# A change to a kernel

A Trainium2 kernel in Tile for eight cores. Each change is traced through the code before it is run; then its result is given, and at the end why.

## The inputs

From the reference program:

~~~python
D_MODEL = 1024
BATCH = 1
SEQ = 1024
DEPTH = 1
CHUNK = 64
A_HEADS = 8
A_DK = 128
A_DV = 128
A_CONV = 4
A_W = A_HEADS * A_DV
B_HEADS = 16
B_DH = 64
B_W = B_HEADS * B_DH
B_PREV_CHUNKS = 8
B_MAX_REL = 256
B_REL_SIZE = CHUNK - 1 + B_MAX_REL + 1
D_FF = 2816
FFN_CONV = 3
N_BRANCHES = 2
IN_SPLITS = (3 * A_W, 4 * A_W, 4 * A_W + A_HEADS, 4 * A_W + 2 * A_HEADS,
             4 * A_W + 2 * A_HEADS + B_W, 4 * A_W + 2 * A_HEADS + 2 * B_W,
             4 * A_W + 2 * A_HEADS + 3 * B_W)
IN_COLS = 4 * A_W + 2 * A_HEADS + 3 * B_W + N_BRANCHES * D_MODEL
DEEPNORM_ALPHA = (2.0 * DEPTH) ** 0.25
DEEPNORM_BETA = (8.0 * DEPTH) ** -0.25
LN_EPS = 1e-5
RMS_EPS = 1e-6
L2_EPS = 1e-6
NEG_INF = -1e30
kernel_name = "hybrid_deltanet_bandattn_convffn_deepnorm_adaln"
~~~

The reference program's inputs, by name, type and shape, before any split over the cores:

~~~text
x: bfloat16 [1, 1024, 1024]
c: bfloat16 [1, 1024]
w_ada: bfloat16 [1, 1024, 6144]
b_ada: bfloat16 [1, 6144]
w_in: bfloat16 [1, 1024, 9232]
b_gate: bfloat16 [1, 2048]
conv_a: bfloat16 [1, 4, 3072]
a_log: bfloat16 [1, 8]
dt_bias: bfloat16 [1, 8]
norm_a: bfloat16 [1, 128]
rel_bias: bfloat16 [1, 16, 320]
w_branch_a: bfloat16 [1, 1024, 1024]
w_branch_b: bfloat16 [1, 1024, 1024]
w_o: bfloat16 [1, 1024, 1024]
ln1_g: bfloat16 [1, 1024]
ln1_b: bfloat16 [1, 1024]
w_up: bfloat16 [1, 1024, 5632]
conv_ffn: bfloat16 [1, 3, 5632]
b_conv_ffn: bfloat16 [1, 5632]
w_down: bfloat16 [1, 2816, 1024]
ln2_g: bfloat16 [1, 1024]
ln2_b: bfloat16 [1, 1024]
~~~

## The kernel

This version passes the check below. Parts that the changes do not touch are left out, as marked.

~~~python
import math
import numpy as np
import ml_dtypes
from contextlib import ExitStack
from concourse import mybir, bass
from concourse.libnrt import PhysicalAddress
from concourse.replica_groups import get_dma_mask_from_physical, logical_to_physical_core_id
BF = mybir.dt.bfloat16
F32 = mybir.dt.float32
AF = mybir.ActivationFunctionType
OP = mybir.AluOpType
RG = [list(range(8))]
ALL = ("core_a", "core_b", "hbm")
ALPHA2 = math.sqrt(2.0)
FT = (128, 128, 96)
def input_shard_spec():
    return {
        "rel_bias": (None, ALL, None),
        "a_log": (None, ALL),
        "dt_bias": (None, ALL),
    }
def _consts():
# ... lines 23 to 33 left out
    cf = np.concatenate([(p <= f).astype(np.float32), np.ones((128, 128), np.float32)], axis=1).astype(np.float32)
    cs = (np.arange(48)[:, None] % 16 == np.arange(16)[None, :]).astype(ml_dtypes.bfloat16)
    return cb, cf, cs
def kernel(tc, ins, outs):
    nc = tc.nc
    out = outs[0]
    PE, V, A, G, SP = nc.tensor, nc.vector, nc.scalar, nc.gpsimd, nc.sync
    mm = PE.matmul
    cb_np, cf_np, cs_np = _consts()
    cs_d = nc.inline_tensor(cs_np, name="const_s")
    cb_d = nc.inline_tensor(cb_np, name="const_b")
    cf_d = nc.inline_tensor(cf_np, name="const_f")
    pid = nc.sync.partition_id()
    es = ExitStack()
    with es:
        per = es.enter_context(tc.sbuf_pool(name="per", bufs=1))
        ms = ExitStack()
        mid = ms.enter_context(tc.sbuf_pool(name="mid", bufs=1))
        dram = es.enter_context(tc.tile_pool(name="dram", bufs=1, space=bass.MemoryType.DRAM))
        ps = es.enter_context(tc.psum_pool(name="ps", bufs=1))
        def pmm(name="mm", dt=F32):
            return ps.tile([128, 512 if dt == F32 else 1024], dt, name=name, tag="mm", bufs=3)
        def pdd(name="d", dt=F32):
            return ps.tile([128, 512 if dt == F32 else 1024], dt, name=name, tag="d", bufs=3)
        def pbig(name="s"):
            return ps.tile([128, 1024], F32, name=name, tag="s", bufs=1)
        vr1 = per.tile([16, 128], BF, name="vr1")
        A.dma_start(out=vr1[0:8, :], in_=ins["c"][0].rearrange("(k p) -> k p", p=128))
        idt = per.tile([128, 128], BF, name="idt")
        A.dma_start(out=idt[:], in_=cb_d[:, 0:128])
        ident = idt[:]
        adaw = per.tile([128, 8, 6, 128], BF, name="adaw", tag="slC")
        wa_v = ins["w_ada"][0].rearrange("(k p) n -> p k n", p=128)
        for m in (0, 1):
            SP.dma_start(out=adaw[:, :, m, :], in_=wa_v[:, :, bass.ds(pid * 128 + m * 1024, 128)])
        SP.dma_start(out=vr1[8:14, :], in_=ins["b_ada"][0].rearrange("(m n) -> m n", m=6)[:, bass.ds(pid * 128, 128)])
        xs = [per.tile([128, 4, 1024], BF, name="xs%d" % h, tag="slA%d" % h) for h in range(2)]
        x_v = ins["x"][0].rearrange("(b p) d -> p b d", p=128)
        for b in range(2):
            SP.dma_start(out=xs[0][:, 2 * b:2 * b + 2, :], in_=x_v[:, 2 * b:2 * b + 2, :])
        al = per.tile([128, 2], BF, name="al")
        SP.dma_start(out=al[:, 0:1], in_=ins["a_log"][0].rearrange("(a b) -> a b", b=1).to_broadcast([128, 1]))
        SP.dma_start(out=al[:, 1:2], in_=ins["dt_bias"][0].rearrange("(a b) -> a b", b=1).to_broadcast([128, 1]))
        rel = per.tile([2, 320], BF, name="rel")
        SP.dma_start(out=rel[:], in_=ins["rel_bias"][0])
        zero = per.tile([128, 128], BF, name="zero")
        V.memset(zero[:], 0.0)
        wps = ps.tile([128, 512], F32, name="wps", tag="s", bufs=1)
        def warm(n):
            for _ in range(n):
                mm(wps[:], zero[:], zero[:].unsqueeze(1).to_broadcast([128, 4, 128]), start=True, stop=True)
        p_ = pdd("vt1p", BF)
        tr_ = PE.transpose(p_[:, 0:14], vr1[0:14, :], idt[0:14, 0:14])
        vc1 = per.tile([128, 14], F32, name="vc1")
        V.tensor_copy(vc1[:], p_[:, 0:14])
        cth = per.tile([128, 8], F32, name="cth")
        A.activation(cth[:], vc1[:, 0:8], AF.Tanh, scale=0.5)
        cT = per.tile([128, 8], BF, name="cT")
        c2 = per.tile([128, 8], F32, name="c2")
        V.scalar_tensor_tensor(c2[:], cth[:], 1.0, vc1[:, 0:8], OP.add, OP.mult)
        V.tensor_scalar(cT[:], c2[:], 0.5, None, OP.mult)
        with tc.issue_after(tr_.ins):
            warm(6)
        def ada(ms, name, gates=()):
            n = len(ms)
            pa = pdd("pa" + name)
            for i, m in enumerate(ms):
                for k in range(8):
                    mm(pa[:, i:i + 1], adaw[:, k, m, :], cT[:, k:k + 1], start=(k == 0), stop=(k == 7))
            my = per.tile([128, n], F32, name="my" + name)
            V.tensor_tensor(my[:], pa[:, 0:n], vc1[:, 8 + ms[0]:8 + ms[0] + n], OP.add)
            for i, m in enumerate(ms):
                if m in (1, 4):
                    V.tensor_scalar(my[:, i:i + 1], my[:, i:i + 1], 1.0, None, OP.add)
            for g_ in gates:
                V.tensor_copy(g_, my[0:1, 0:1])
            al_ = per.tile([128, 8, n], F32, name="all" + name)
            with tc.collective(replica_groups=RG, shared_outs=[al_[:]], sems=1) as cc:
                inc = cc.remote_dma_broadcast_einops(al_[:], my[:], remote_sem=cc.sems[0], repeat="R p f -> S p R f")
                cc.wait_inc(cc.sems[0], inc, acquire=[al_[:]])
            return al_
        wi_all = [per.tile([128, 4, 8, 128], BF, name="wi_all%d" % i, tag="slD%d" % i) for i in range(2)]
        mod1 = ada((0, 1), "a", [wi_all[0][0:1, 0, 0, 0:1]])
        wi_v = ins["w_in"][0].rearrange("(k p) n -> p k n", p=128)
        wi = {}
        def load_wi(nm, off):
            wi[nm] = wi_all[len(wi) // 4][:, len(wi) % 4]
            SP.dma_start(out=wi[nm], in_=wi_v[:, :, bass.ds(pid * 128 + off, 128)])
        load_wi("k", 1024)
        vca = per.tile([12, 128], BF, name="vca")
        vr = per.tile([32, 128], BF, name="vr")
        V.memset(vr[:], 0.0)
        SP.dma_start(out=vca[:], in_=ins["conv_a"][0].rearrange("j (s n) -> j s n", s=3)[:, :, bass.ds(pid * 128, 128)])
        for b in range(2):
            SP.dma_start(out=xs[1][:, 2 * b:2 * b + 2, :], in_=x_v[:, 4 + 2 * b:6 + 2 * b, :])
        wba = per.tile([128, 8, 2], BF, name="wba")
# ... lines 130 to 132 left out
        cb = per.tile([128, 11, 128], BF, name="cb")
        SP.dma_start(out=cb[:], in_=cb_d[:, :].rearrange("p (a b) -> p a b", a=11))
        cf = per.tile([128, 2, 128], F32, name="cf")
        SP.dma_start(out=cf[:], in_=cf_d[:, :].rearrange("p (a b) -> p a b", a=2))
        SP.dma_start(out=vr[0:8, :], in_=ins["ln1_g"][0].rearrange("(k p) -> k p", p=128))
        SP.dma_start(out=vr[8:16, :], in_=ins["ln1_b"][0].rearrange("(k p) -> k p", p=128))
        SP.dma_start(out=vr[16:17, :], in_=ins["norm_a"][:, :])
        SP.dma_start(out=vr[17:19, :], in_=ins["b_gate"][0].rearrange("(m n) -> m n", m=2)[:, bass.ds(pid * 128, 128)])
        vrf = per.tile([8, 352], BF, name="vrf")
        SP.dma_start(out=vrf[0:6, :], in_=ins["conv_ffn"][0].rearrange("j (g n) -> j g n", g=2)[:, :, bass.ds(pid * 352, 352)])
        SP.dma_start(out=vrf[6:8, :], in_=ins["b_conv_ffn"][0].rearrange("(g n) -> g n", g=2)[:, bass.ds(pid * 352, 352)])
        cs = per.tile([48, 16], BF, name="cs")
        SP.dma_start(out=cs[:], in_=cs_d[:, :])
        load_wi("v", 2048)
        for m in (2, 3, 4, 5):
            SP.dma_start(out=adaw[:, :, m, :], in_=wa_v[:, :, bass.ds(pid * 128 + m * 1024, 128)])
        for nm, off in (("qb", 4112), ("kb", 5136)):
            load_wi(nm, off)
        wvb = per.tile([128, 8, 128], BF, name="wvb")
        SP.dma_start(out=wvb[:], in_=wi_v[:, :, bass.ds(pid * 128 + 6160, 128)])
        for nm, off in (("z", 3072), ("ga", 7184), ("gb", 8208)):
            load_wi(nm, off)
        ext = mid.tile([2, 768], BF, name="ext", tag="S", bufs=2)
        V.tensor_copy(ext[:, 0:384], rel[:, 319:320].to_broadcast([2, 384]))
        V.tensor_copy(ext[:, 383:703], rel[:, ::-1])
        V.tensor_copy(ext[:, 702:768], rel[:, 0:1].to_broadcast([2, 66]))
        extd = dram.tile([2, 768], BF, name="extd")
        SP.dma_start(out=extd[:], in_=ext[:])
        bias = mid.tile([128, 2, 640], BF, name="bias")
        ebase = extd[:]
        bfls = []
        for h in range(2):
            src = bass.AP(ebase.tensor, ebase.offset + h * 768, [[1, 128], [1, 640]])
            bfl = mid.tile([128, 640], BF, name="bfl", tag="Pm", bufs=2)
            bfls.append(bfl)
            SP.dma_start(out=bfl[:], in_=src)
        xo = per.tile([128, 1024], BF, name="xo")
        SP.dma_start(out=xo[:], in_=ins["x"][0][bass.ds(pid * 128, 128), :])
        hT = per.tile([128, 8, 1024], BF, name="hT", tag="slB")
        warm(6)
        def make_hT(hf):
            for k2 in range(4):
                pt = pmm("xt", BF) if k2 % 2 == 0 else pdd("xt", BF)
                for kk in range(2):
                    for b in range(4):
                        PE.transpose(pt[:, kk * 512 + b * 128:kk * 512 + (b + 1) * 128], xs[hf][:, b, (2 * k2 + kk) * 128:(2 * k2 + kk + 1) * 128], ident)
                for kk in range(2):
                    k = 2 * k2 + kk
                    dst, src = hT[:, k, hf * 512:(hf + 1) * 512], pt[:, kk * 512:(kk + 1) * 512]
                    if k2 % 2 == 0 or (k2 == 3 and kk == 1):
                        V.tensor_scalar(dst, src, mod1[:, k, 1:2], mod1[:, k, 0:1], OP.mult, OP.add)
                    else:
                        A.activation(dst, src, AF.Identity, scale=mod1[:, k, 1:2], bias=mod1[:, k, 0:1])
        last_mm = [None]
        def projh(nm, h, pool_=pmm):
            p_ = pool_("pj" + nm)
            for k in range(8):
                last_mm[0] = mm(p_[:], wi[nm][:, k, :], hT[:, k, h * 512:(h + 1) * 512], start=(k == 0), stop=(k == 7))
            return p_
        def proj(nm):
            for h in range(2):
                yield h, projh(nm, h)
        pre = mid.tile([128, 1027], BF, name="pre", tag="pre", bufs=2)
        V.memset(pre[:, 0:3], 0.0)
        make_hT(0)
        warm(4)
        p_ = projh("k", 0)
        with tc.issue_after(last_mm[0].ins):
            make_hT(1)
        A.copy(pre[:, 3:515], p_[:])
        A.copy(pre[:, 515:1027], projh("k", 1)[:])
        pt = pdd("vtp", BF)
        PE.transpose(pt[:, 0:12], vca[:], idt[0:12, 0:12])
        vcc = per.tile([128, 12], F32, name="vcc")
        V.tensor_copy(vcc[:], pt[:, 0:12])
        dgA = per.tile([128, 12, 128], BF, name="dgA", tag="dg")
        for s_ in (1, 0, 2):
            for j in range(4):
                i = j * 3 + s_
                V.tensor_scalar(dgA[:, i, :], ident, vcc[:, i:i + 1], None, OP.mult)
        raw = {}
        def conv(nm, s, pre):
            y = mid.tile([128, 1024], BF, name="raw" + nm)
            for h in range(2):
                p_ = pmm("cv" + nm)
                for j in range(4):
                    mm(p_[:], dgA[:, j * 3 + s, :], pre[:, j + h * 512:j + h * 512 + 512], start=(j == 0), stop=(j == 3))
                th = mid.tile([128, 512], F32, name="th", tag="thz", bufs=2)
                A.activation(th[:], p_[:], AF.Tanh, scale=0.5)
                V.scalar_tensor_tensor(y[:, h * 512:(h + 1) * 512], th[:], 1.0, p_[:], OP.add, OP.mult)
            raw[nm] = y
        def convproj(nm, s):
            pre = mid.tile([128, 1027], BF, name="pre", tag="pre", bufs=2)
            V.memset(pre[:, 0:3], 0.0)
            for h, p_ in proj(nm):
                A.copy(pre[:, 3 + h * 512:3 + (h + 1) * 512], p_[:])
            conv(nm, s, pre)
        conv("k", 1, pre)
        pba = pdd("pba")
# ... lines 232 to 234 left out
        ba = mid.tile([128, 8, 2], F32, name="ba")
        V.tensor_copy(ba[:].rearrange("p a b -> p (a b)"), pba[:, 0:16])
        sm = mid.tile([128, 40, 8], F32, name="sm")
        NH = mid.tile([128, 8], F32, name="NH")
        V.memset(NH[:], -0.5)
        negea = per.tile([128, 1], F32, name="negea")
        A.activation(negea[:], al[:, 0:1], AF.Exp)
        V.tensor_scalar(negea[:], negea[:], -1.0, None, OP.mult)
        onesb = per.tile([128, 128], BF, name="onesb")
        V.memset(onesb[:], 1.0)
        s_ = lambda i: sm[:, i, :]
        def sumsq(nm, dst, sc, eps):
            sq = mid.tile([128, 1024], BF, name="sq", tag="pre", bufs=2)
            V.tensor_tensor(sq[:], raw[nm][:], raw[nm][:], OP.mult)
            pss = pdd("pss")
            for n in range(8):
                mm(pss[:, n:n + 1], sq[:, n * 128:(n + 1) * 128], onesb[:, 0:1], start=True, stop=True)
            V.tensor_scalar(dst, pss[:, 0:8], sc, eps, OP.mult, OP.add)
        sumsq("k", s_(0), 1.0, 4e-6)
        A.activation(s_(8), ba[:, :, 0], AF.Tanh, scale=0.5)
        V.tensor_scalar(s_(8), s_(8), 0.5, 0.5, OP.mult, OP.add)
        V.tensor_scalar(s_(9), ba[:, :, 1], al[:, 1:2], None, OP.add)
        V.scalar_tensor_tensor(s_(10), s_(9), -1.0, s_(9), OP.mult, OP.max)
        A.activation(s_(11), s_(10), AF.Tanh, scale=0.5)
        V.tensor_scalar(s_(1), s_(8), 1e-18, None, OP.max)
        V.tensor_scalar(s_(2), s_(11), 0.5, 0.5, OP.mult, OP.add)
        A.activation(sm[:, 4:7, :], sm[:, 0:3, :], AF.Ln)
        V.tensor_scalar(s_(12), s_(9), 0.0, None, OP.max)
        V.tensor_tensor(s_(12), s_(12), s_(6), OP.subtract)
        V.tensor_scalar(s_(13), s_(12), negea[:, 0:1], None, OP.mult)
        pg = pdd("pg")
        mm(pg[:, 0:8], cf[:, 0, :], s_(13), start=True, stop=True)
# ... lines 267 to 272 left out
        Lh = mid.tile([128, 3, 2, 8], BF, name="Lh")
# ... lines 274 to 280 left out
        plt = pdd("plt", BF)
        PE.transpose(plt[0:48, 0:128], Lh[:].rearrange("p a b c -> p (a b c)"), ident)
        LT = mid.tile([48, 128], BF, name="LT")
        V.tensor_copy(LT[:], plt[0:48, 0:128])
        A.activation(sm[:, 24:28, :], sm[:, 16:20, :], AF.Exp)
        V.tensor_scalar(s_(28), s_(8), 0.5, None, OP.mult)
        VK = mid.tile([128, 8, 256], BF, name="VK")
        KQ = mid.tile([128, 8, 256], BF, name="KQ")
        qeg = mid.tile([128, 8, 128], BF, name="qeg")
        bc = lambda ap: ap.unsqueeze(2).to_broadcast([128, 8, 128])
        last_row = [None]
        def rowb(p_, a, n, c, last, first=False):
            last_row[0] = mm(p_[:, c * 128:(c + 1) * 128], cs[:, a * 8 + n:a * 8 + n + 1].to_broadcast([48, 128]), LT[:],
               start=first, stop=last, skip_group_check=True)
        def decay(a, mask, gg):
            pd = pdd("pdA")
            mm(pd[:], ident, cb[:, mask, :].unsqueeze(1).to_broadcast([128, 4, 128]), start=True, stop=False, skip_group_check=True)
            for c in range(4):
                rowb(pd, a, gg * 4 + c, c, c == 3)
            E = mid.tile([128, 4, 128], F32, name="E", tag="E", bufs=2)
            for c in range(4):
                n = gg * 4 + c
                A.activation(E[:, c, :], pd[:, c * 128:(c + 1) * 128], AF.Exp, bias=sm[:, 20, n:n + 1])
            return E
        idb4 = ident.unsqueeze(1).to_broadcast([128, 4, 128])
        NL = [per.tile([128, 7, 4, 128], BF, name="NL%d" % gg, tag="slA%d" % gg) for gg in range(2)]
        TT, T = [], []
        for gg in range(2):
# ... lines 309 to 313 left out
            E = decay(0, 8, gg)
            NAT = mid.tile([128, 4, 128], BF, name="NAT", tag="NAT", bufs=2)
            V.scalar_tensor_tensor(NAT[:].rearrange("p a b -> p (a b)"), pG[:], -1.0,
                                   E[:].rearrange("p a b -> p (a b)"), OP.mult, OP.mult)
            for l in range(7):
                eng = V if l < 2 else G
                eng.tensor_tensor(NL[gg][:, l], NAT[:], cb[:, 1 + l, :].unsqueeze(1).to_broadcast([128, 4, 128]), OP.mult)
                if l == 0:
                    tt = mid.tile([128, 4, 128], BF, name="TT%d" % gg)
# ... lines 323 to 327 left out
        wd_v = ins["w_down"][0].rearrange("(R f) n -> f R n", f=352)
        wbr["w_o"] = per.tile([128, 8, 1024], BF, name="w_o", tag="slC")
# ... lines 330 to 332 left out
        for nm in ("w_branch_a", "w_branch_b"):
            wbr[nm] = per.tile([128, 8, 1024], BF, name=nm, tag=nm)
# ... lines 335 to 341 left out
        vc = per.tile([128, 56], F32, name="vc")
        V.tensor_copy(vc[:, 0:48], pt[:, 0:48])
        V.tensor_copy(vc[0:96, 48:56], pt[0:96, 48:56])
        f4 = lambda t_: t_[:].rearrange("p a b -> p (a b)")
        def half(ap, l, o):
            return ap.rearrange("p (a t s) -> p a t s", t=2, s=1 << l)[:, :, o, :]
        def half4(ap, l, o):
            return ap.rearrange("p c (a t s) -> p (c a) t s", t=2, s=1 << l)[:, :, o, :]
        def ps4(p_, l):
            return p_[:, 0:256].rearrange("p (c s) -> p c s", s=1 << l)
        for gg in range(2):
# ... lines 353 to 355 left out
            t_ = mid.tile([128, 4, 128], BF, name="T%d" % gg)
            V.tensor_copy(f4(t_), p_[:, 0:512])
            T.append(t_)
        idf = mid.tile([128, 4, 128], BF, name="idf")
        V.tensor_copy(idf[:], idb4)
        for l in range(1, 7):
            for gg in range(2):
                X = mid.tile([128, 4, 128], BF, name="X", tag="X", bufs=4)
# ... lines 364 to 382 left out
        m2b = per.tile([128, 8, 2], BF, name="m2b")
        V.tensor_scalar(m2b[:, :, 0], mod2[:, :, 0], 1.0 / math.sqrt(ALPHA2), None, OP.mult)
        V.tensor_scalar(m2b[:, :, 1], mod2[:, :, 3], 1.0 / math.sqrt(ALPHA2), None, OP.mult)
        grow = per.tile([128, 2, 1024], BF, name="grow")
        for i in range(2):
            for h in range(2):
                p_ = pmm("pgr")
                for c in range(4):
                    mm(p_[:, c * 128:(c + 1) * 128], m2b[:, h * 4 + c, i:i + 1].to_broadcast([128, 128]), ident, start=True, stop=True)
                A.copy(grow[:, i, h * 512:(h + 1) * 512], p_[:])
        GB2 = per.tile([128, 2, 8], F32, name="GB2")
        V.tensor_tensor(GB2[:, 0, :], vc[:, 0:8], mod2[:, :, 2], OP.mult)
        V.tensor_tensor(GB2[:, 1, :], vc[:, 8:16], mod2[:, :, 2], OP.mult)
        V.tensor_tensor(GB2[:, 1, :], GB2[:, 1, :], mod2[:, :, 1], OP.add)
        for gg in range(2):
# ... lines 398 to 400 left out
            eq = mid.tile([128, 512], F32, name="eq", tag="E", bufs=2)
            A.activation(eq[:], pd[:], AF.Exp)
            V.tensor_tensor(qeg[:, gg * 4:gg * 4 + 4, :].rearrange("p a b -> p (a b)"), raw["q"][:, gg * 512:(gg + 1) * 512], eq[:], OP.mult)
            E = decay(1, 9, gg)
            pG = pmm("pG")
            for c in range(4):
                n = gg * 4 + c
                mm(pG[:, c * 128:(c + 1) * 128], raw["k"][:, n * 128:(n + 1) * 128], raw["q"][:, n * 128:(n + 1) * 128], start=True, stop=True)
            V.tensor_tensor(KQ[:, gg * 4:gg * 4 + 4, 128:256], pG[:].rearrange("p (a b) -> p a b", a=4), E[:], OP.mult)
        sumsq("q", s_(31), 1.28e-4, 1.28e-4 * 4e-6)
        pk = pdd("pk", BF)
        for n in range(8):
            PE.transpose(pk[:, n * 128:(n + 1) * 128], raw["k"][:, n * 128:(n + 1) * 128], ident)
        pk3 = pk[:].rearrange("p (a b) -> p a b", a=8)
        V.tensor_tensor(VK[:, :, 128:256], pk3, bc(s_(24)), OP.mult)
        V.tensor_tensor(KQ[:, :, 0:128], pk3, bc(s_(27)), OP.mult)
        pv = pdd("pvt", BF)
        for n in range(8):
            PE.transpose(pv[:, n * 128:(n + 1) * 128], raw["v"][:, n * 128:(n + 1) * 128], ident)
        V.tensor_tensor(VK[:, :, 0:128], pv[:].rearrange("p (a b) -> p a b", a=8), bc(s_(28)), OP.mult)
        UW = mid.tile([128, 8, 256], BF, name="UW")
        NMT = mid.tile([128, 8, 128], BF, name="NMT", tag="NMT")
        Q2 = qeg
        for n2 in range(4):
            p_ = pdd("puw")
            for c in range(2):
                n = n2 * 2 + c
                mm(p_[:, c * 256:(c + 1) * 256], TT[n // 4][:, n % 4, :], VK[:, n, :], start=True, stop=True)
            A.copy(UW[:, n2 * 2:n2 * 2 + 2, :].rearrange("p a b -> p (a b)"), p_[:])
            p_ = pdd("pmq")
            for c in range(2):
                n = n2 * 2 + c
                mm(p_[:, c * 256:(c + 1) * 256], UW[:, n, 128:256], KQ[:, n, :], start=True, stop=True)
            p3 = p_[:].rearrange("p (a b) -> p a b", a=2)
            A.mul(NMT[:, n2 * 2:n2 * 2 + 2, :], p3[:, :, 0:128], -1.0)
            V.tensor_tensor(Q2[:, n2 * 2:n2 * 2 + 2, :], qeg[:, n2 * 2:n2 * 2 + 2, :], p3[:, :, 128:256], OP.subtract)
        Sb = mid.tile([128, 8, 128], BF, name="Sb", tag="rawq")
        Sf = mid.tile([128, 128], F32, name="Sf", tag="Sf", bufs=2)
        V.memset(Sb[:, 0, :], 0.0)
        V.memset(Sf[:], 0.0)
        osb = mid.tile([128, 1024], BF, name="osb", tag="rawv")
        sqo = mid.tile([128, 1024], BF, name="sqo", tag="pre", bufs=2)
        for gg in range(2):
            po = pdd("po")
            for c in range(4):
                n = gg * 4 + c
                if n < 7:
                    p_ = pdd("pS")
                    mm(p_[:, 0:128], KQ[:, n, 0:128], UW[:, n, 0:128], start=True, stop=False)
                    mm(p_[:, 0:128], NMT[:, n, :], Sb[:, n, :], start=False, stop=True)
                    V.scalar_tensor_tensor(Sb[:, n + 1, :], Sf[:], sm[:, 26, n:n + 1], p_[:, 0:128], OP.mult, OP.add)
                    Sf2 = mid.tile([128, 128], F32, name="Sf", tag="Sf", bufs=2)
                    V.scalar_tensor_tensor(Sf2[:], Sf[:], sm[:, 26, n:n + 1], p_[:, 0:128], OP.mult, OP.add)
                    Sf = Sf2
                mm(po[:, c * 128:(c + 1) * 128], UW[:, n, 0:128], KQ[:, n, 128:256], start=True, stop=False)
                mm(po[:, c * 128:(c + 1) * 128], Sb[:, n, :], Q2[:, n, :], start=False, stop=True)
            A.activation(sqo[:, gg * 512:(gg + 1) * 512], po[:], AF.Square)
            A.copy(osb[:, gg * 512:(gg + 1) * 512], po[:])
        for k in range(8):
            G.tensor_tensor(wbr["w_o"][:, k, :], wbr["w_o"][:, k, :], grow[:, 0, :], OP.mult)
        wd1 = [per.tile([128, 4, 1024], BF, name="wd1%d" % h, tag="slA%d" % h) for h in range(2)]
        for h in range(2):
            SP.dma_start(out=wd1[h][:], in_=wd_v[128:256, 4 * h:4 * h + 4, :])
        for r in range(8):
            G.tensor_tensor(wd1[r // 4][:, r % 4, :], wd1[r // 4][:, r % 4, :], grow[:, 1, :], OP.mult)
        for h in range(2):
            p_ = pbig("pfl")
            mm(p_[:, 0:512], cb[:, 10, :], bfls[h][:, 0:512], start=True, stop=True)
            mm(p_[:, 512:640], cb[:, 10, :], bfls[h][:, 512:640], start=True, stop=True)
            A.copy(bias[:, h, :], p_[:, 0:640])
        V.memset(bias[0:64, :, 576:640], -1e30)
        V.memset(bias[64:128, :, 0:64], -1e30)
        qz = mid.tile([128, 2, 1024], BF, name="qz")
        G.memset(qz[64:128, 0, :], 0.0)
        G.memset(qz[0:64, 1, :], 0.0)
        for h, p_ in proj("qb"):
# ... lines 477 to 479 left out
        kB = mid.tile([128, 1024], BF, name="kB")
        for h, p_ in proj("kb"):
            A.copy(kB[:, h * 512:(h + 1) * 512], p_[:])
        vB = mid.tile([128, 8, 128], BF, name="vB")
        for b in range(8):
            p_ = pmm("pv")
            for k in range(8):
                mm(p_[:, 0:128], hT[:, k, b * 128:(b + 1) * 128], wvb[:, k, :], start=(k == 0), stop=(k == 7))
            A.copy(vB[:, b, :], p_[:, 0:128])
        gsb = mid.tile([128, 8, 2, 128], BF, name="gsb")
        hb = per.tile([128, 2], F32, name="hb")
        V.tensor_scalar(hb[:], vc[:, 17:19], 0.5, None, OP.mult)
        def gate_half(gi, h):
            p_ = projh(("ga", "gb")[gi], h, pdd)
            th = mid.tile([128, 512], F32, name="thz", tag="thz", bufs=2)
            A.activation(th[:], p_[:], AF.Tanh, scale=0.5, bias=hb[:, gi:gi + 1])
            G.tensor_scalar(gsb[:, h * 4:h * 4 + 4, gi, :], th[:].rearrange("p (a b) -> p a b", a=4), 0.5, 0.5, OP.mult, OP.add)
        oB = mid.tile([128, 8, 128], BF, name="oB")
        mx = mid.tile([128, 16, 4], F32, name="mx")
        def unit(b, hd):
            nb = min(b, 4) + 1
            W = nb * 128
            k0 = (b - nb + 1) * 128
            j0 = 640 - W
            i_ = b * 2 + hd
            p_ = pbig("sc")
            for c0 in range(0, W, 512):
                cw = min(512, W - c0)
                mm(p_[:, c0:c0 + cw], qz[:, hd, b * 128:(b + 1) * 128], kB[:, k0 + c0:k0 + c0 + cw], start=True, stop=True)
            S = mid.tile([128, 640], F32, name="S", tag="S", bufs=2)
            V.tensor_tensor_reduce(S[:, 0:W], p_[:, 0:W], bias[:, hd, j0:640], -1.0, 3e38, OP.add, OP.min, mx[:, i_, 1:2])
            Pm = mid.tile([128, 640], BF, name="Pm", tag="Pm", bufs=2)
            A.activation(Pm[:, 0:W], S[:, 0:W], AF.Exp, bias=mx[:, i_, 1:2], scale=-1.0, accum_out=mx[:, i_, 2:3])
            V.reciprocal(mx[:, i_, 3:4], mx[:, i_, 2:3])
            pt = pmm("pP", BF)
            for c in range(nb):
                PE.transpose(pt[:, c * 128:(c + 1) * 128], Pm[:, c * 128:(c + 1) * 128], ident)
            PT = mid.tile([128, 640], BF, name="PT", tag="PT", bufs=2)
            V.tensor_copy(PT[:, 0:W], pt[:, 0:W])
            po_ = pmm("pPV")
            for c in range(nb):
                mm(po_[:, 0:64], PT[:, c * 128:(c + 1) * 128], vB[:, b - nb + 1 + c, 64 * hd:64 * hd + 64], start=(c == 0), stop=(c == nb - 1))
            A.mul(oB[:, b, 64 * hd:64 * hd + 64], po_[:, 0:64], mx[:, i_, 3:4])
        obT = mid.tile([128, 8, 128], BF, name="obT")
        def flush(bs):
            pt = pmm("pob", BF)
            for b in bs:
                PE.transpose(pt[:, b * 128:(b + 1) * 128], oB[:, b, :], ident)
            c0, c1 = bs[0], bs[-1] + 1
            V.tensor_copy(obT[:, c0:c1, :].rearrange("p a b -> p (a b)"), pt[:, c0 * 128:c1 * 128])
# ... lines 530 to 532 left out
        zs = mid.tile([128, 1024], BF, name="zs")
        for h, p_ in proj("z"):
            th = mid.tile([128, 512], F32, name="thz", tag="thz", bufs=2)
# ... lines 536 to 545 left out
        rh = mid.tile([128, 2, 8], BF, name="rh")
# ... lines 547 to 549 left out
        nw2 = per.tile([128, 1], F32, name="nw2")
        V.tensor_scalar(nw2[:], vc[:, 16:17], 0.5, None, OP.mult)
        oaT = mid.tile([128, 8, 128], BF, name="oaT", tag="rawk")
        for gg in range(2):
            p_ = pdd("prr")
            for c in range(4):
                n = gg * 4 + c
                for i in range(2):
                    mm(p_[:, c * 128:(c + 1) * 128], rh[:, i, n:n + 1].to_broadcast([128, 128]), ident, start=(i == 0), stop=(i == 1))
            V.scalar_tensor_tensor(oaT[:, gg * 4:gg * 4 + 4, :].rearrange("p a b -> p (a b)"), osb[:, gg * 512:(gg + 1) * 512], nw2[:, 0:1], p_[:], OP.mult, OP.mult)
        def a2a(src, name):
            dst = per.tile(list(src.shape), BF, name=name)
            with tc.collective(replica_groups=RG, shared_outs=[dst[:]], sems=1) as cc:
                inc = cc.remote_dma_broadcast_einops(dst[:], src[:], remote_sem=cc.sems[0], rearrange="R p S f -> S p R f")
                cc.wait_inc(cc.sems[0], inc, acquire=[dst[:]])
            return dst
        oaR = a2a(oaT, "oaR")
        for i, b in enumerate((5, 6, 7, 2, 1, 0)):
            for hd in range(2):
                unit(b, hd)
            if i < 4:
                gate_half(i // 2, i % 2)
            if i == 3:
                flush((3, 4, 5, 6, 7))
                gR = per.tile([128, 8, 256], BF, name="gR")
                gsv = gsb[:].rearrange("p s g t -> p s (g t)")
                with tc.collective(replica_groups=RG, shared_outs=[gR[:]], sems=1) as cc:
                    inc = cc.remote_dma_broadcast_einops(gR[:], gsv, remote_sem=cc.sems[0], rearrange="R p S f -> S p R f")
                    cc.wait_inc(cc.sems[0], inc, acquire=[gR[:]])
        flush((0, 1, 2))
        obR = a2a(obT, "obR")
        wd = [per.tile([128, 8, 1024], BF, name="wd0", tag="slB"), wd1, None]
        for h in range(2):
            SP.dma_start(out=wd[0][:, 4 * h:4 * h + 4, :], in_=wd_v[0:128, 4 * h:4 * h + 4, :])
        dgF = per.tile([128, 3, 96], BF, name="dgF", tag="dg")
        for i in range(3):
            G.tensor_scalar(dgF[0:96, i, :], idt[0:96, 0:96], vc[0:96, 48 + 2 * i:49 + 2 * i], None, OP.mult)
        ms.close()
        p3 = es.enter_context(tc.sbuf_pool(name="p3", bufs=1, reuse_waits="tile"))
        lnr = p3.tile([128, 4, 1024], BF, name="lnr")
        wup = p3.tile([128, 8, 2, 352], BF, name="wup")
        for g in range(2):
            A.copy(wup[0:1, 0, g, 0:1], obR[0:1, 0, 0:1])
        for i in range(4):
            A.copy(lnr[0:1, i, 0:1], obR[0:1, 0, 0:1])
        wu_v = ins["w_up"][0].rearrange("(k p) n -> p k n", p=128)
        for g in range(2):
            SP.dma_start(out=wup[:, :, g, :], in_=wu_v[:, :, bass.ds(pid * 352 + g * 2816, 352)])
        for i, nm in enumerate(("ln1_g", "ln1_b", "ln2_g", "ln2_b")):
            SP.dma_start(out=lnr[:, i, :], in_=ins[nm][0:1, :].to_broadcast([128, 1024]))
        def fold(t):
            for r in range(8):
                V.tensor_tensor(wd[t][0:FT[t], r, :], wd[t][0:FT[t], r, :], grow[0:FT[t], 1, :], OP.mult)
        fold(0)
        mT = p3.tile([128, 8, 128], BF, name="mT")
        for jj in range(2):
            pp = []
            for nm, src in (("w_branch_a", oaR), ("w_branch_b", obR)):
                p_ = pdd("pbr") if nm == "w_branch_a" else pmm("pbr")
                for c in range(4):
                    j = jj * 4 + c
                    for r in range(8):
                        mm(p_[:, c * 128:(c + 1) * 128], wbr[nm][:, r, j * 128:(j + 1) * 128], src[:, r, :], start=(r == 0), stop=(r == 7))
                pp.append(p_)
            ta = p3.tile([128, 2, 4, 128], F32, name="ta", tag="ta", bufs=1)
# ... lines 615 to 617 left out
        def lnstats(p_, name, nmr=True):
            st = per.tile([128, 2, 6], F32, name="st" + name)
            for h in range(2):
                V.bn_stats(st[:, h, :], p_[h][:])
            mv = per.tile([128, 4], F32, name="mv" + name)
            V.bn_aggr(mv[:, 0:2], st[:].rearrange("p a b -> p (a b)"))
            V.tensor_scalar(mv[:, 2:3], mv[:, 1:2], 1e-5 / ALPHA2, None, OP.add)
            G.tensor_tensor(mv[:, 2:3], mv[:, 2:3], NHp[:], OP.pow)
            if nmr:
                V.scalar_tensor_tensor(mv[:, 3:4], mv[:, 0:1], -1.0, mv[:, 2:3], OP.mult, OP.mult)
            return mv
        NHp = per.tile([128, 1], F32, name="NHp")
# ... lines 630 to 637 left out
        xn = p3.tile([128, 1024], BF, name="xn")
        V.tensor_scalar(xn[:, 0:512], pw[0][:], mv[:, 2:3], mv[:, 3:4], OP.mult, OP.add)
        A.activation(xn[:, 512:1024], pw[1][:], AF.Identity, scale=mv[:, 2:3], bias=mv[:, 3:4])
        h2 = p3.tile([128, 4, 8, 32], BF, name="h2")
        for ks, pool_ in (((0, 1, 2), pdd), ((5, 6, 7), pmm), ((3, 4), pdd)):
            pt = pool_("pxn", BF)
            for c, k in enumerate(ks):
                PE.transpose(pt[:, c * 128:(c + 1) * 128], xn[:, k * 128:(k + 1) * 128], ident)
            for c, k in enumerate(ks):
                src = pt[:, c * 128:(c + 1) * 128].rearrange("p (a b) -> p a b", a=4)
                if k < 5:
                    last_h2 = V.tensor_scalar(h2[:, :, k, :], src, GB2[:, 0, k:k + 1], GB2[:, 1, k:k + 1], OP.mult, OP.add)
                else:
                    A.activation(h2[:, :, k, :], src, AF.Identity, scale=GB2[:, 0, k:k + 1], bias=GB2[:, 1, k:k + 1])
        h2A = per.tile([128, 2, 8, 256], BF, name="h2A", tag="slD0")
        h2B = per.tile([128, 8, 512], BF, name="h2B", tag="slD1")
        pieces = [(h2A[:, 0], h2[:, 0:1]), (h2A[:, 1], h2[:, 1:2]), (h2B[:], h2[:, 2:4])]
        with tc.collective(replica_groups=RG, shared_outs=[h2A[:], h2B[:]], sems=3) as cc:
            incs = [cc.remote_dma_broadcast_einops(d_, s_.rearrange("p q k t -> p (q k t)"), remote_sem=cc.sems[i], repeat="R p f -> S p R f")
                    for i, (d_, s_) in enumerate(pieces)]
            for i in range(3):
                cc.wait_inc(cc.sems[i], incs[i], acquire=[pieces[i][0]])
        wd[2] = p3.tile([128, 8, 1024], BF, name="wd2")
        for h in range(2):
            V.tensor_copy(wd[2][0:1, 4 * h, 0:1], h2A[0:1, 0, 0, 0:1])
            SP.dma_start(out=wd[2][0:96, 4 * h:4 * h + 4, :], in_=wd_v[256:352, 4 * h:4 * h + 4, :])
        x1 = p3.tile([128, 1024], BF, name="x1")
        with tc.issue_after(last_h2.ins):
            V.tensor_tensor(x1[:], xn[:], lnr[:, 0, :], OP.mult)
            V.tensor_tensor(x1[:], x1[:], lnr[:, 1, :], OP.add)
        up = []
        for i in range(6):
            u_ = p3.tile([128, 1026], BF, name="up%d" % i)
            V.memset(u_[:, 0:2], 0.0)
            up.append(u_)
        def up_tile(hf, t):
            M = FT[t]
            for g in range(2):
                p_ = pmm("pup") if g else pdd("pup")
                w_ = lambda k: wup[:, k, g, t * 128:t * 128 + M]
                dst = up[g * 3 + t][0:M, 2:1026].rearrange("m (r h q t) -> m h q r t", r=8, h=2, q=2)[:, hf]
                if hf == 0:
                    for q in range(2):
                        for k in range(8):
                            mm(p_[0:M, q * 256:(q + 1) * 256], w_(k), h2A[:, q, :, k * 32:(k + 1) * 32], start=(k == 0), stop=(k == 7))
                    src = p_[0:M, :].rearrange("m (q r t) -> m q r t", q=2, r=8)
                else:
                    for k in range(8):
                        mm(p_[0:M, :], w_(k), h2B[:].rearrange("p r (q k t) -> p k q r t", q=2, k=8)[:, k], start=(k == 0), stop=(k == 7))
                    src = p_[0:M, :].rearrange("m (q r t) -> m q r t", q=2, r=8)
                if g == 0:
                    A.copy(dst, src)
                else:
                    V.tensor_copy(dst, src)
        aR = []
        for t in range(3):
            up_tile(0, t)
            up_tile(1, t)
            M = FT[t]
            at = p3.tile([128, 8, 128], BF, name="at%d" % t)
            if M < 128:
                G.memset(at[M:128], 0.0)
            for h in range(2):
                hs = slice(h * 512, (h + 1) * 512)
                sg = p3.tile([128, 512], BF, name="sg", tag="sg", bufs=2)
# ... lines 703 to 706 left out
                for g in range(2):
# ... lines 708 to 713 left out
                    ac = p3.tile([128, 512], F32, name="ac", tag="ac", bufs=4)
# ... lines 715 to 718 left out
                if t == 2:
                    A.activation(sg[0:M, :], acs[0][0:M, :], AF.Silu, bias=col(6))
                else:
                    A.activation(sg[0:M, :], acs[0][0:M, :], AF.Silu)
                V.tensor_tensor(a_o, acs[1][0:M, :], sg[0:M, :], OP.mult)
            aR.append(a2a(at, "aR%d" % t))
            if t == 0:
                fold(2)
        py = [pdd("py0"), pmm("py1")]
        for h in range(2):
            sl = slice(h * 512, (h + 1) * 512)
            mm(py[h][:], ident, x1[:, sl], start=True, stop=False)
        for t in range(3):
            M = FT[t]
            for h in range(2):
                sl = slice(h * 512, (h + 1) * 512)
                for r in range(8):
                    w_ = wd[t][:, r, :] if t != 1 else wd[1][r // 4][:, r % 4, :]
                    mm(py[h][:], aR[t][0:M, r, :], w_[0:M, sl], start=False, stop=(t == 2 and r == 7))
        mv = lnstats(py, "2", False)
        yo = p3.tile([128, 1024], BF, name="yo")
        yf = p3.tile([128, 1024], F32, name="yf", tag="ta")
        for h in range(2):
            sl = slice(h * 512, (h + 1) * 512)
            V.scalar_tensor_tensor(yf[:, sl], py[h][:], mv[:, 0:1], lnr[:, 2, sl], OP.subtract, OP.mult)
        for h in range(2):
            sl = slice(h * 512, (h + 1) * 512)
            V.scalar_tensor_tensor(yo[:, sl], yf[:, sl], mv[:, 2:3], lnr[:, 3, sl], OP.mult, OP.add)
        yR = [wbr["w_branch_a"][:, 0:4, :], wbr["w_branch_b"][:, 0:4, :]]
        hs = [slice(0, 512), slice(512, 1024)]
        with tc.collective(replica_groups=RG, shared_outs=yR, sems=4) as cc:
            for arm in tc.SwitchCoreId([mybir.EngineType.Pool], n=128):
# ... lines 751 to 754 left out
                for h in range(2):
                    cc.remote_dma(yR[me // 4][:, me % 4, hs[h]], yo[:, hs[h]], remote_sem=cc.sems[2 * (me // 4) + h], pid=dst.pnc, routing_id=dst.rid,
                                  dma_engine_mask=mask(me))
                if me == 0:
# ... lines 759 to 762 left out
        SP.dma_start(out=extd[0:1, 0:8], in_=yo[0:1, 512:520])
# ... lines 764 to 767 left out
~~~

## The check

Each version is built for the chip and then run in the instruction-level simulator with its race detector on. The run must end, and the outputs must be finite and agree with the reference within bounds. A version can fail by a data race, a semaphore race, a deadlock, NaN or inf, wrong values, a read of memory that it has not written, or a refusal by the build. The simulator fills memory that was never written with NaN and refuses most reads of bytes that still belong to an earlier tile. Tile gives a tile its slot at its first write; tiles of one tag take their slots in the order in which the code first writes them, while other ready work may be reordered; a deadlock over slots is found when the kernel is built.

## Change 1, to the kernel above

~~~diff
--- before.py
+++ after.py
@@ -57,16 +57,17 @@
             return ps.tile([128, 512 if dt == F32 else 1024], dt, name=name, tag="d", bufs=3)
         def pbig(name="s"):
             return ps.tile([128, 1024], F32, name=name, tag="s", bufs=1)
-        vr1 = per.tile([16, 128], BF, name="vr1")
-        A.dma_start(out=vr1[0:8, :], in_=ins["c"][0].rearrange("(k p) -> k p", p=128))
+        vr0 = per.tile([8, 128], BF, name="vr0")
+        vr1 = per.tile([6, 128], BF, name="vr1")
+        A.dma_start(out=vr0[:], in_=ins["c"][0].rearrange("(k p) -> k p", p=128))
         idt = per.tile([128, 128], BF, name="idt")
         A.dma_start(out=idt[:], in_=cb_d[:, 0:128])
         ident = idt[:]
         adaw = per.tile([128, 8, 6, 128], BF, name="adaw", tag="slC")
         wa_v = ins["w_ada"][0].rearrange("(k p) n -> p k n", p=128)
+        SP.dma_start(out=vr1[:], in_=ins["b_ada"][0].rearrange("(m n) -> m n", m=6)[:, bass.ds(pid * 128, 128)])
         for m in (0, 1):
             SP.dma_start(out=adaw[:, :, m, :], in_=wa_v[:, :, bass.ds(pid * 128 + m * 1024, 128)])
-        SP.dma_start(out=vr1[8:14, :], in_=ins["b_ada"][0].rearrange("(m n) -> m n", m=6)[:, bass.ds(pid * 128, 128)])
         xs = [per.tile([128, 4, 1024], BF, name="xs%d" % h, tag="slA%d" % h) for h in range(2)]
         x_v = ins["x"][0].rearrange("(b p) d -> p b d", p=128)
         for b in range(2):
@@ -82,18 +83,22 @@
         def warm(n):
             for _ in range(n):
                 mm(wps[:], zero[:], zero[:].unsqueeze(1).to_broadcast([128, 4, 128]), start=True, stop=True)
+        warm(2)
         p_ = pdd("vt1p", BF)
-        tr_ = PE.transpose(p_[:, 0:14], vr1[0:14, :], idt[0:14, 0:14])
+        PE.transpose(p_[:, 0:8], vr0[:], idt[0:8, 0:8])
         vc1 = per.tile([128, 14], F32, name="vc1")
-        V.tensor_copy(vc1[:], p_[:, 0:14])
+        V.tensor_copy(vc1[:, 0:8], p_[:, 0:8])
         cth = per.tile([128, 8], F32, name="cth")
         A.activation(cth[:], vc1[:, 0:8], AF.Tanh, scale=0.5)
         cT = per.tile([128, 8], BF, name="cT")
         c2 = per.tile([128, 8], F32, name="c2")
         V.scalar_tensor_tensor(c2[:], cth[:], 1.0, vc1[:, 0:8], OP.add, OP.mult)
         V.tensor_scalar(cT[:], c2[:], 0.5, None, OP.mult)
+        p_ = pdd("vt2p", BF)
+        tr_ = PE.transpose(p_[:, 0:6], vr1[:], idt[0:6, 0:6])
+        V.tensor_copy(vc1[:, 8:14], p_[:, 0:6])
         with tc.issue_after(tr_.ins):
-            warm(6)
+            warm(4)
         def ada(ms, name, gates=()):
             n = len(ms)
             pa = pdd("pa" + name)
@@ -169,7 +174,6 @@
         xo = per.tile([128, 1024], BF, name="xo")
         SP.dma_start(out=xo[:], in_=ins["x"][0][bass.ds(pid * 128, 128), :])
         hT = per.tile([128, 8, 1024], BF, name="hT", tag="slB")
-        warm(6)
         def make_hT(hf):
             for k2 in range(4):
                 pt = pmm("xt", BF) if k2 % 2 == 0 else pdd("xt", BF)
@@ -195,7 +199,6 @@
         pre = mid.tile([128, 1027], BF, name="pre", tag="pre", bufs=2)
         V.memset(pre[:, 0:3], 0.0)
         make_hT(0)
-        warm(4)
         p_ = projh("k", 0)
         with tc.issue_after(last_mm[0].ins):
             make_hT(1)
@@ -284,9 +287,10 @@
         V.tensor_copy(LT[:], plt[0:48, 0:128])
         A.activation(sm[:, 24:28, :], sm[:, 16:20, :], AF.Exp)
         V.tensor_scalar(s_(28), s_(8), 0.5, None, OP.mult)
-        VK = mid.tile([128, 8, 256], BF, name="VK")
-        KQ = mid.tile([128, 8, 256], BF, name="KQ")
-        qeg = mid.tile([128, 8, 128], BF, name="qeg")
+        VK = per.tile([128, 8, 256], BF, name="VK", tag="w00")
+        KQ = per.tile([128, 8, 256], BF, name="KQ", tag="w01")
+        QN = per.tile([128, 2, 8, 128], BF, name="QN", tag="w03")
+        qeg, NMT = QN[:, 0], QN[:, 1]
         bc = lambda ap: ap.unsqueeze(2).to_broadcast([128, 8, 128])
         last_row = [None]
         def rowb(p_, a, n, c, last, first=False):
@@ -418,8 +422,7 @@
         for n in range(8):
             PE.transpose(pv[:, n * 128:(n + 1) * 128], raw["v"][:, n * 128:(n + 1) * 128], ident)
         V.tensor_tensor(VK[:, :, 0:128], pv[:].rearrange("p (a b) -> p a b", a=8), bc(s_(28)), OP.mult)
-        UW = mid.tile([128, 8, 256], BF, name="UW")
-        NMT = mid.tile([128, 8, 128], BF, name="NMT", tag="NMT")
+        UW = per.tile([128, 8, 256], BF, name="UW", tag="w02")
         Q2 = qeg
         for n2 in range(4):
             p_ = pdd("puw")
@@ -461,8 +464,17 @@
         wd1 = [per.tile([128, 4, 1024], BF, name="wd1%d" % h, tag="slA%d" % h) for h in range(2)]
         for h in range(2):
             SP.dma_start(out=wd1[h][:], in_=wd_v[128:256, 4 * h:4 * h + 4, :])
-        for r in range(8):
-            G.tensor_tensor(wd1[r // 4][:, r % 4, :], wd1[r // 4][:, r % 4, :], grow[:, 1, :], OP.mult)
+        lnr = per.tile([128, 4, 1024], BF, name="lnr", tag="slD0")
+        for i, nm in enumerate(("ln1_g", "ln1_b", "ln2_g", "ln2_b")):
+            SP.dma_start(out=lnr[:, i, :], in_=ins[nm][0:1, :].to_broadcast([128, 1024]))
+        wd0 = [per.tile([128, 2, 1024], BF, name="wd0%d" % h, tag="w0%d" % h) for h in range(4)]
+        for h in range(4):
+            SP.dma_start(out=wd0[h][:], in_=wd_v[0:128, 2 * h:2 * h + 2, :])
+        def fold(eng, t, rs):
+            for r in rs:
+                w_ = wd0[r // 2][:, r % 2, :] if t == 0 else wd1[r // 4][:, r % 4, :] if t == 1 else wd2[:, r, :]
+                eng.tensor_tensor(w_[0:FT[t]], w_[0:FT[t]], grow[0:FT[t], 1, :], OP.mult)
+        fold(G, 1, range(8))
         for h in range(2):
             p_ = pbig("pfl")
             mm(p_[:, 0:512], cb[:, 10, :], bfls[h][:, 0:512], start=True, stop=True)
@@ -564,6 +576,7 @@
                 cc.wait_inc(cc.sems[0], inc, acquire=[dst[:]])
             return dst
         oaR = a2a(oaT, "oaR")
+        fold(G, 0, range(6))
         for i, b in enumerate((5, 6, 7, 2, 1, 0)):
             for hd in range(2):
                 unit(b, hd)
@@ -578,29 +591,25 @@
                     cc.wait_inc(cc.sems[0], inc, acquire=[gR[:]])
         flush((0, 1, 2))
         obR = a2a(obT, "obR")
-        wd = [per.tile([128, 8, 1024], BF, name="wd0", tag="slB"), wd1, None]
-        for h in range(2):
-            SP.dma_start(out=wd[0][:, 4 * h:4 * h + 4, :], in_=wd_v[0:128, 4 * h:4 * h + 4, :])
+        wd2 = per.tile([128, 8, 1024], BF, name="wd2", tag="slB")
+        def load_wd2(h):
+            SP.dma_start(out=wd2[0:96, 4 * h:4 * h + 4, :], in_=wd_v[256:352, 4 * h:4 * h + 4, :])
+        load_wd2(0)
         dgF = per.tile([128, 3, 96], BF, name="dgF", tag="dg")
         for i in range(3):
             G.tensor_scalar(dgF[0:96, i, :], idt[0:96, 0:96], vc[0:96, 48 + 2 * i:49 + 2 * i], None, OP.mult)
         ms.close()
         p3 = es.enter_context(tc.sbuf_pool(name="p3", bufs=1, reuse_waits="tile"))
-        lnr = p3.tile([128, 4, 1024], BF, name="lnr")
         wup = p3.tile([128, 8, 2, 352], BF, name="wup")
         for g in range(2):
             A.copy(wup[0:1, 0, g, 0:1], obR[0:1, 0, 0:1])
-        for i in range(4):
-            A.copy(lnr[0:1, i, 0:1], obR[0:1, 0, 0:1])
+        A.copy(wd2[0:1, 4, 0:1], obR[0:1, 0, 0:1])
         wu_v = ins["w_up"][0].rearrange("(k p) n -> p k n", p=128)
         for g in range(2):
             SP.dma_start(out=wup[:, :, g, :], in_=wu_v[:, :, bass.ds(pid * 352 + g * 2816, 352)])
-        for i, nm in enumerate(("ln1_g", "ln1_b", "ln2_g", "ln2_b")):
-            SP.dma_start(out=lnr[:, i, :], in_=ins[nm][0:1, :].to_broadcast([128, 1024]))
-        def fold(t):
-            for r in range(8):
-                V.tensor_tensor(wd[t][0:FT[t], r, :], wd[t][0:FT[t], r, :], grow[0:FT[t], 1, :], OP.mult)
-        fold(0)
+        load_wd2(1)
+        fold(V, 0, (6, 7))
+        fold(V, 2, range(4))
         mT = p3.tile([128, 8, 128], BF, name="mT")
         for jj in range(2):
             pp = []
@@ -649,7 +658,7 @@
                     last_h2 = V.tensor_scalar(h2[:, :, k, :], src, GB2[:, 0, k:k + 1], GB2[:, 1, k:k + 1], OP.mult, OP.add)
                 else:
                     A.activation(h2[:, :, k, :], src, AF.Identity, scale=GB2[:, 0, k:k + 1], bias=GB2[:, 1, k:k + 1])
-        h2A = per.tile([128, 2, 8, 256], BF, name="h2A", tag="slD0")
+        h2A = p3.tile([128, 2, 8, 256], BF, name="h2A")
         h2B = per.tile([128, 8, 512], BF, name="h2B", tag="slD1")
         pieces = [(h2A[:, 0], h2[:, 0:1]), (h2A[:, 1], h2[:, 1:2]), (h2B[:], h2[:, 2:4])]
         with tc.collective(replica_groups=RG, shared_outs=[h2A[:], h2B[:]], sems=3) as cc:
@@ -657,10 +666,6 @@
                     for i, (d_, s_) in enumerate(pieces)]
             for i in range(3):
                 cc.wait_inc(cc.sems[i], incs[i], acquire=[pieces[i][0]])
-        wd[2] = p3.tile([128, 8, 1024], BF, name="wd2")
-        for h in range(2):
-            V.tensor_copy(wd[2][0:1, 4 * h, 0:1], h2A[0:1, 0, 0, 0:1])
-            SP.dma_start(out=wd[2][0:96, 4 * h:4 * h + 4, :], in_=wd_v[256:352, 4 * h:4 * h + 4, :])
         x1 = p3.tile([128, 1024], BF, name="x1")
         with tc.issue_after(last_h2.ins):
             V.tensor_tensor(x1[:], xn[:], lnr[:, 0, :], OP.mult)
@@ -723,7 +728,7 @@
                 V.tensor_tensor(a_o, acs[1][0:M, :], sg[0:M, :], OP.mult)
             aR.append(a2a(at, "aR%d" % t))
             if t == 0:
-                fold(2)
+                fold(G, 2, range(4, 8))
         py = [pdd("py0"), pmm("py1")]
         for h in range(2):
             sl = slice(h * 512, (h + 1) * 512)
@@ -733,7 +738,7 @@
             for h in range(2):
                 sl = slice(h * 512, (h + 1) * 512)
                 for r in range(8):
-                    w_ = wd[t][:, r, :] if t != 1 else wd[1][r // 4][:, r % 4, :]
+                    w_ = wd0[r // 2][:, r % 2, :] if t == 0 else wd1[r // 4][:, r % 4, :] if t == 1 else wd2[:, r, :]
                     mm(py[h][:], aR[t][0:M, r, :], w_[0:M, sl], start=False, stop=(t == 2 and r == 7))
         mv = lnstats(py, "2", False)
         yo = p3.tile([128, 1024], BF, name="yo")
~~~

### Trace

1. Hunks in order.
 - a: `vr1` [16,128] becomes `vr0` [8,128] plus `vr1` [6,128]. The `b_ada` load moves ahead of the `adaw` loads.
 - b: `warm(2)` is added. One 14-column transpose becomes two, with an extra "d" PSUM tile `vt2p`. `vc1` is written in two parts, and `warm(6)` becomes `warm(4)`.
 - c: two later `warm` calls are removed.
 - d: `VK`, `KQ`, `QN` and `UW` move from `mid` to `per`, tags w00, w01, w03 and w02. `qeg` and `NMT` become views of `QN`.
 - e: `lnr` moves to `per` tag slD0, loaded before `proj("qb")`. `wd0` becomes four tiles on w00..w03. `fold` takes an engine, a tile index and rows.
 - f: `fold(G, 0, range(6))` follows `oaR`.
 - g: `wd2` takes slB, in two loads, the second behind a one-element write. V folds the remaining rows of `wd0` and rows 0..3 of `wd2`.
 - h: `h2A` moves from slD0 to `p3`; the old `wd[2]` block goes.
 - i: G folds `wd2` rows 4..7 after t=0, and the final matmul selects its weights anew.

2. Vectors. `vr0[:]` is written whole by the A DMA, and `vr1[:]` whole by SP (6 rows of 128). The transposes write `p_[:, 0:8]` and `p_[:, 0:6]`: even bf16 counts with unit step from the bank's start. The Trainium skill warns that an odd count or a stepped output damages neighbours; neither occurs. The identities are [8,8] and [6,6], matching the partitions. `vc1` 0:8 is written before `cth`, and 8:14 before `ada` reads `vc1[:, 8 + ms[0]:...]`: first 8:10 for (0,1), highest column 13. Every column has a writer.

3. Warm-ups. `warm(2)` reads `zero`, set by `V.memset(zero[:], 0.0)` just above, and writes `wps`, which no printed line reads. The removed calls wrote only `wps`, so no value or needed wait goes with them. The "d" tag has three slots; `vt1p` and `vt2p` are each drained by a V copy before `pa` matters. This closes.

4. Scan buffers. Bytes per partition: `VK` 8*256*2 = 4096, as are `KQ` and `UW`; `QN` 2*8*128*2 = 4096; each `wd0` tile 2*1024*2 = 4096. The sizes match. Could a `wd0` DMA land while the scan still reads? Trip h=0 reuses `VK`, last read by the `puw` matmuls at n=7. h=1 reuses `KQ`, last read by the `po` matmul at n=7. h=2 reuses `UW`, same loop. h=3 reuses `QN`, read through `NMT[:, n, :]` to n=6 and `Q2[:, n, :]` to n=7. All those reads precede the loads in code, and the release of each tile depends on all accessors. No `wd0` load is needed by the scan, so no cycle arises. Views of views are already indexed in this code (`wi[nm][:, k, :]`), so `NMT[:, n2 * 2:n2 * 2 + 2, :]` has shape [128,2,128] as before. `Q2` still subtracts in place within its own half of `QN`.

5. `lnr` on slD0. `wi_all[0]` is 4*8*128*2 = 8192 bytes and `lnr` is 4*1024*2 = 8192. `load_wi` picks `wi_all[len(wi) // 4]`. Printed loads are k, v, qb, kb, z, ga, gb; the q load must sit in the left-out lines 130 to 132, since `raw["q"]` is used. So qb is index 3 of `wi_all[0]`, and its reader `proj("qb")` stands after the `lnr` DMAs in code. Does `lnr` overwrite qb, or wait on something that waits on it?
 The slot is given at `lnr`'s first write, and the old tile's release depends on every accessor, the qb matmuls included. So the `lnr` DMA is held until those 16 matmuls finish; it does not overwrite.
 For a cycle, the qb matmuls would have to need something behind `lnr` on SP. They read `hT` and qb, both loaded or made long before, and need "mm" slots drained by A and V. Their results go to `qz`, whose `G.memset` stands behind `fold(G, 1, range(8))`. That fold needs `wd1`, whose SP loads stand before `lnr`, and `grow`. The `wd0` loads behind `lnr` feed `fold(G, 0, ...)`, which is after the memsets on G. The chain is acyclic even if SP keeps code order. The V and A work before `proj("qb")` uses `bfls`, loaded early. The result is a delay only.

6. `fold` selection. t=0: r=0 → `wd0[0][:, 0]`, r=5 → `wd0[2][:, 1]`, r=7 → `wd0[3][:, 1]`. G takes 0..5 and V takes 6 and 7, so all eight are scaled once. t=1: r=0..7 by G, once. t=2: V 0..3, G 4..7, partitions 0:96, once. The nested conditional in the last matmul gives the same rows. `wd2` is a closure name, first evaluated at `fold(V, 2, ...)`, after its assignment. G operands are all SBUF bf16, the same form as the earlier `wd1` multiply. The G fold of `wd2` precedes the `py` matmuls in code, and a tracked dependency orders them.

7. `wd2` on slB. `hT` and `wd2` are both 16 KiB. `hT`'s last printed reads are the projections, gates and `vB`, all before `load_wd2(0)`. The second half has `A.copy(wd2[0:1, 4, 0:1], obR...)`, then a DMA over [0:96, 4:8], which covers that element; write-after-write is tracked. Partitions 96..127 are never written, but every read is `[0:FT[t]]` or `[0:M]`, with 96. Nothing unwritten is read.

8. `h2A` in `p3`. It is 2*8*256*2 = 8192 bytes, written only by peers' remote DMAs. Could a peer write while this core still reads a `mid` tile there? The collective lists `shared_outs=[h2A[:], h2B[:]]`, and peers wait for ready signals. Opening the collective takes `h2A`'s space, and the pool is made with `reuse_waits="tile"`, so waits for the older tiles belong there. Also, each core's send depends on `h2`, which follows both branch inputs, hence on `obR` from every core; `obR` depends on this core's last `flush`, late in the `mid` phase. How the builder attaches the pool's waits to a remote output is not printed; nothing visible skips them.
 Removing `wd[2]`'s gate also removes a read of `h2A`, but `up_tile` still reads it after `wait_inc`. `lnr` in slD0 lives to the end, and `h2A` no longer claims that slot, so the two do not collide.

9. Space. During `mid`: `per` +16384 (w00..w03), `mid` −(3*4096 + 2*2048) = −16384, plus 256 for the extra vector tile. During `p3`: `per` +16384, `p3` −8192 (`lnr`) −16384 (`wd2`) +8192 (`h2A`) = −16384. Net about +256 bytes in either phase. The total cannot be formed from the printed lines. The tag "NMT" could be shared by a left-out line, which is not visible.

10. Weighing. No printed line gives a certain failure. The riskiest new access is the `lnr` load placed before the last reader of its slot's older tile; the release depending on all accessors, with the acyclic chain of step 5, closes it. Next is `h2A` as a remote target in reused memory, covered by `shared_outs` and `reuse_waits="tile"`. A pass is the forecast, with a residue for a slot deadlock or a reuse race.

Verdict before the run: it passes the check (chance of passing: 76 in 100).

### Result

The version passed the check.

## Why change 1 passed

A near version was refused by the build:

~~~text
AssertionError: Invalid engine Activation for AP AP(tensor=DRamTensorHandle(name='b_ada', shape=VecI64([1, 6144]), dtype=dt.bfloat16, base_partition=0, manual_sbuf_range=None, manual_base_name=None, donated_from=None), offset=RuntimeValue(val=BinaryOp(left=RuntimeValue(val=RegisterHandle(name="SP_tmp_partition_id_94", engine=SP), min_val=0, max_val=7, guaranteed_mod_val=0, out_of_modulus=1), right=RuntimeValue(val=128, min_val=128, max_val=128, guaranteed_mod_val=0, out_of_modulus=128), op=mult), min_val=0, max_val=896, guaranteed_mod_val=0, out_of_modulus=128), ap=[[1024, 6], [1, 128]], const_val=None, runtime_checks=(), dep_tracking_offset=None)
~~~

From that version to this one:

~~~diff
--- before.py
+++ after.py
@@ -66,7 +66,7 @@
         adaw = per.tile([128, 8, 6, 128], BF, name="adaw", tag="slC")
         wa_v = ins["w_ada"][0].rearrange("(k p) n -> p k n", p=128)
+        SP.dma_start(out=vr1[:], in_=ins["b_ada"][0].rearrange("(m n) -> m n", m=6)[:, bass.ds(pid * 128, 128)])
         for m in (0, 1):
             SP.dma_start(out=adaw[:, :, m, :], in_=wa_v[:, :, bass.ds(pid * 128 + m * 1024, 128)])
-        A.dma_start(out=vr1[:], in_=ins["b_ada"][0].rearrange("(m n) -> m n", m=6)[:, bass.ds(pid * 128, 128)])
         xs = [per.tile([128, 4, 1024], BF, name="xs%d" % h, tag="slA%d" % h) for h in range(2)]
         x_v = ins["x"][0].rearrange("(b p) d -> p b d", p=128)
~~~

The place most easily broken is the issuing engine of the `b_ada` load. The code makes the core index with `pid = nc.sync.partition_id()`, and the load's source is sliced by `bass.ds(pid * 128, 128)`. The near version issued it as `A.dma_start(out=vr1[:], ...)`. Its build stopped with "Invalid engine Activation", and the message prints the offset as a value of `SP_tmp_partition_id_94`, `engine=SP`, times 128. The rule, from the message: an address computed from an SP register is refused on an Activation DMA.

This version issues `SP.dma_start(out=vr1[:], ...)`, so queue and register belong to one engine. The two printed DMAs left on Activation, `A.dma_start(out=vr0[:], in_=ins["c"][0]...)` and `A.dma_start(out=idt[:], in_=cb_d[:, 0:128])`, have fixed addresses with no `pid`. In the kernel before the change the same `b_ada` slice was already loaded by SP.

The load also moves ahead of the two `adaw` loads. Nothing it needs comes from them: `vr1` is its own tile, written whole, and `pid` is made earlier.

The other risky place, `lnr` taking slot `slD0`, is safe because the old tile's release depends on all its accessors, the `proj("qb")` matmuls among them.

On a chip. No chip run of this version is shown, and a pass in the simulator leaves that open.

The trace in hindsight. Step 5 carried the forecast: it closed the `slD0` reuse with an acyclic chain, and the pass settles that doubt for the simulator. Step 2 noted that SP writes `vr1` but never asked which engine owns `pid`, the point the near version's refusal turns on.

Step 8 is false in "written only by peers' remote DMAs". The repeat push reaches every receiver from all eight senders, so one of the eight `R` slices of `h2A` comes from the core itself; the conclusion stands.

Step 5's index 3 for qb rests on a q load in left-out lines. Step 8's `reuse_waits` is a guess about the builder. Step 9 formed no space total; the build's acceptance settles that.

To carry over. When a DMA is moved to another issuing engine or rewritten, check which engine produced each register in its address: a slice by `pid` from `nc.sync.partition_id()` was refused on Activation and built on SP.
